# A change to a kernel

A Trainium2 kernel in raw Bass. Each change is traced through the code before it is run; then its result is given, and at the end why.

## The inputs

From the reference program:

~~~python
D_MODEL = 1024
BATCH = 1
SEQ = 1024
DEPTH = 1
SSD_HEADS = 8
SSD_HEAD_DIM = 64
SSD_INNER = SSD_HEADS * SSD_HEAD_DIM
SSD_GROUPS = 2
SSD_STATE = 128
SSD_CONV = 4
SSD_CHUNK = 128
SSD_XBC = SSD_INNER + 2 * SSD_GROUPS * SSD_STATE
DT_MIN = 0.001
DT_MAX = 0.1
MLA_HEADS = 8
MLA_NOPE = 64
MLA_ROPE = 32
MLA_QK = MLA_NOPE + MLA_ROPE
MLA_V = 64
MLA_Q_RANK = 256
MLA_KV_RANK = 128
MLA_INNER = MLA_HEADS * MLA_V
ROPE_THETA = 10000.0
ATTN_BLOCK = 128
MAX_POS_OFFSET = 4096
D_MIX = SSD_INNER + MLA_INNER
IN_SPLITS = (SSD_INNER, SSD_XBC, SSD_HEADS, MLA_Q_RANK, MLA_KV_RANK, MLA_ROPE)
D_IN_PROJ = sum(IN_SPLITS)
MOE_GROUPS = 4
MOE_EXPERTS_PER_GROUP = 8
MOE_EXPERTS = MOE_GROUPS * MOE_EXPERTS_PER_GROUP
MOE_TOP_K = 2
MOE_FF = 256
N_MOD = 6
EPS = 1e-6
kernel_name = "hymba_ssd_mla_hmoe_block"
~~~

The reference program's inputs, by name, type and shape:

~~~text
x: float32 [1, 1024, 1024]
c: float32 [1, 1024]
positions: int32 [1, 1024]
ada_w: float32 [1, 1024, 6144]
ada_b: float32 [1, 6144]
pre_norm_mix: float32 [1, 1024]
post_norm_mix: float32 [1, 1024]
pre_norm_ffn: float32 [1, 1024]
post_norm_ffn: float32 [1, 1024]
w_in: float32 [1, 1024, 1960]
conv_w: float32 [1, 4, 1024]
conv_b: float32 [1, 1024]
dt_bias: float32 [1, 8]
a_log: float32 [1, 8]
d_skip: float32 [1, 8]
ssd_norm: float32 [1, 512]
q_norm: float32 [1, 256]
w_uq: float32 [1, 256, 8, 96]
kv_norm: float32 [1, 128]
w_ukv: float32 [1, 128, 8, 128]
mla_out_norm: float32 [1, 512]
w_out: float32 [1, 1024, 1024]
w_group_router: float32 [1, 1024, 4]
b_group_router: float32 [1, 4]
w_expert_router: float32 [1, 1024, 32]
b_expert_router: float32 [1, 4, 8]
w_gate: float32 [1, 32, 1024, 256]
w_up: float32 [1, 32, 1024, 256]
w_down: float32 [1, 32, 256, 1024]
~~~

## The kernel

This version passes the check below. Parts that the changes do not touch are left out, as marked.

~~~python
import math
from contextlib import ExitStack
import numpy as np
import concourse.bass as bass
from concourse import mybir
F32 = mybir.dt.float32
BF16 = mybir.dt.bfloat16
I32 = mybir.dt.int32
ALU = mybir.AluOpType
ACT = mybir.ActivationFunctionType
AX_X = mybir.AxisListType.X
P = 128
# ... lines 13 to 18 left out
def hybrid_block(nc, x, c, positions, ada_w, ada_b, pre_norm_mix, post_norm_mix, pre_norm_ffn,
# ... lines 20 to 22 left out
    _, T, D = x.shape
    NT = T // P
# ... lines 25 to 38 left out
    HR = ROPE // 2
    QC = RQ // P
    REST = H + RQ + RKV + ROPE
    NG, EPG = b_expert_router.shape[1:]
    E = NG * EPG
# ... lines 44 to 46 left out
    HALF = 512
# ... lines 48 to 50 left out
    with ctx:
        def sem(name):
            return ctx.enter_context(nc.semaphore(name))
        at = [(nc.sbuf_base + 31) // 32 * 32]
# ... lines 55 to 60 left out
        ones = keep("ones", [P, P])
        tri = keep("tri", [P, P])
        tri_lt = keep("tri_lt", [P, P])
        iota_row = keep("iota_row", [P, P])
# ... lines 65 to 69 left out
        B2 = keep("B2", [P, D])
# ... lines 71 to 76 left out
        FRONT = at[0]
# ... lines 78 to 103 left out
        HT = P // 2
        RING = 6
        NTILE = (E + 2 * T // HT) // 2
        assert 2 * NTILE <= P
        idx_i = keep("idx_i", [P, NTILE], I32)
        dst_i = keep("dst_i", [P, NTILE], I32)
        v_tab = keep("v_tab", [P, 2, NT])
# ... lines 111 to 114 left out
        REGION = at[0]
        def place(name, off, shape, dt=F32):
            return nc.alloc_sbuf_tensor_at(name, shape, dt, offset=REGION + off)
        W_IN_B = KC * w_in.shape[2] * 4
        R_A = 0
# ... lines 120 to 122 left out
        R_U = R_Z + NT * IN_SSD * 4
        LAT = REST - H
        R_S = R_U + NT * LAT * 4
        R_END = R_S + 24576
# ... lines 127 to 143 left out
        junk = place("junk", R_END, [P, D])
# ... lines 145 to 181 left out
        cat_T = [place(f"cat_T{i}", o, [P, KC, P]) for i, o in enumerate((R_A + 90112, R_S))]
        h2 = [big(f"h2_{i}", R_U + 4096 * i) for i in range(2)]
        x2 = [big(f"x2_{i}", R_S + 4096 * (i + 1)) for i in range(2)]
        y_sc = big("y_sc", R_S + 12288)
        h2_rows = nc.dram_tensor("h2_rows", [T, D], F32).ap()
        y_rows = nc.dram_tensor("y_rows", [2 * T, D], F32).ap()
        x2_rows = nc.dram_tensor("x2_rows", [T, D], F32).ap()
        w_r = place("w_r", SLIM + 14 * 256, [P, KC, NG + E])
        fold = place("fold", R_U + 4096, [P, KC, P])
        fold_r = place("fold_r", R_U + 4096, [P, KC, NG + E])
        LANE = HT
        front = lambda name, off, shape: nc.alloc_sbuf_tensor_at(name, shape, F32, offset=FRONT + off)
        logits = front("logits", 0, [P, NT, NG + E])
# ... lines 195 to 201 stand in the diff
        rank, high, lane = (front(f"rank{i}", 3904 + 64 * i, [P, 2, NT]) for i in range(3))
# ... lines 203 to 210 stand in the diff
        picked = place("picked", R_S + 20480, [P, 2, NT, E])
# ... lines 212 to 221 stand in the diff
        assert len(W_OFF) == RING and all(o % 32 == 0 for o in W_OFF) and E * 4 == 128
        UNIT = 8
# ... lines 224 to 229 left out
        xg_T = [nc.alloc_sbuf_tensor_at(f"xg_T{i}", [P, KC, P], F32, offset=SPENT + 4096 * i) for i in range(2)]
        y_e = [place(f"y_e{i}", R_A + 24576 + 4096 * i, [P, D]) for i in range(2)]
        near_gu = place("near_gu", R_RT, [P, 2, KC * FF])
        near_dn = [nc.alloc_sbuf_tensor_at(f"near_dn{i}", [P, D], F32, offset=o) for i, o in enumerate((SPENT + 8192, FRONT))]
# ... lines 234 to 243 left out
        PS = ctx.enter_context(nc.psum_tensor("PS", [P, 8, HALF], F32))
        BANK = [PS[:, i, :] for i in range(8)]
        def on_pe(t):
            return sum(1 for v in PE_TILES if v < t)
        def pe_sum(t):
            n = PE_TILES.index(t) % 4 * 2
            return PS[:, n:n + 2, :].rearrange("p a n -> p (a n)")
        NAMES = """c_loaded small_loaded masks_made x_loaded0 x_loaded1 x_loaded2 x_loaded3 x_loaded4 x_loaded5 x_loaded6 x_loaded7
# ... lines 252 to 259 left out
            ssd_diag ssd_off ssd_state ssd_cbm ssd_arg ssd_xd ssd_xsk ssd_m ssd_y1 ssd_prev ssd_b ssd_exp
            ssd_xds ssd_prevd ssd_y ssd_offr fold_pool fold_pe fold_dve w_out_loaded ssd_ysum y_sq_done cat_done catT_done catT_act catT_dve yo_done
            yo_sq y_out x_res_loaded0 x_res_loaded1 x2_done x2_sq h2_half h2_done h2_stored0 h2_stored1 h2T_done
            h2T_act h2T_dve lg_done lg_read w_r_loaded rt_both w_loaded0 w_loaded1 w_loaded2 w_loaded3 w_loaded4 w_loaded5 pool_step dve_step""".split()
        S = {n: sem(n) for n in NAMES}
# ... lines 265 to 271 stand in the diff
            hT_dve unit_done unit_act unit_dve z_done z_read rest_done rest_read conv_done conv_silu consts_T
            consts_read kpe_step kpe_spread cn_done cT_done cT_read rope_step kn_done kn_act kn_dve qn_done qn_act qn_dve
            kpeT_done kpe_act kpe_dve kpe_copied pad_zeroed qpe_done qpeT_done qpe_act qpe_dve v_done v_read w_up_loaded trig_done c_sq_done angle_done""".split()
        S.update({new: S[old] for new, old in zip(LATE, EARLY, strict=False)})
        assert len(LATE) <= len(EARLY)
# ... lines 277 to 293 left out
        QUAD = NT // 2
# ... lines 295 to 309 left out
        def _(sp):
# ... lines 311 to 357 left out
            sp.dma_start(w_r[:, :, 0:NG], w_group_router[0].rearrange("(p k) n -> p k n", k=KC)).then_inc(S["w_r_loaded"], 16)
            sp.dma_start(w_r[:, :, NG:], w_expert_router[0].rearrange("(p k) n -> p k n", k=KC)).then_inc(S["w_r_loaded"], 16)
# ... lines 360 to 368 left out
        def _(pool):
            def link(ins):
                pool_steps[0] += 1
                ins.then_inc(S["pool_step"], 1)
                pool.wait_ge(S["pool_step"], pool_steps[0])
# ... lines 374 to 417 left out
            pool.tensor_tensor(f(dt_abs), f(dt_abs), f(dt_x), ALU.subtract).then_inc(S["dt_pos"], 1)
# ... lines 419 to 451 left out
        def _(act):
# ... lines 453 to 493 left out
            act.dma_start(rb_row[:, 0:NG], rows(b_group_router[0])).then_inc(S["small_loaded"], 16)
            act.dma_start(rb_row[:, NG:], rows(b_expert_router[0].rearrange("g e -> (g e)"))).then_inc(S["small_loaded"], 16)
# ... lines 496 to 583 left out
        def _(dve):
            step = step_dve
            def mark(ins):
                step[0] += 1
                ins.then_inc(S["dve_step"], 1)
                return step[0]
            def link(ins):
                dve.wait_ge(S["dve_step"], mark(ins))
# ... lines 592 to 599 left out
            def ada_chunk(n):
# ... lines 601 to 603 left out
                if k == 0:
                    if part > 1:
                        dve.wait_ge(S["mod_summed"], 4 * (part - 1))
                    ins = dve.tensor_scalar(acc[:, :], buf[:, :], c_act[:, 0:1], None, ALU.mult)
                else:
                    ins = dve.scalar_tensor_tensor(acc[:, :], buf[:, :], c_act[:, k:k + 1], acc[:, :],
                                                   ALU.mult, ALU.add)
                ins.then_inc(S["ada_step"], 1)
# ... lines 612 to 662 left out
            wide = [P, NT, HR]
# ... lines 664 to 678 left out
            def mod_rows(part):
                dve.wait_ge(S["rows_loaded"], 48)
                first, second = ((G1, B2), (A2, G2))[part - 1]
                for q in range(4):
# ... lines 683 to 685 left out
                    if part == 1 and q >= 2:
                        ins = dve.tensor_copy(o, b)
                    elif part == 2 and q < 2:
                        ins = dve.scalar_tensor_tensor(o, b, 1.0, o, ALU.add, ALU.mult)
                    else:
                        ins = dve.tensor_tensor(o, b, o, ALU.mult)
                    ins.then_inc(S["mod_rows_ready"], 1)
# ... lines 693 to 710 left out
            def conv(ct):
# ... lines 712 to 719 left out
                for j in range(PAD):
                    ins = dve.scalar_tensor_tensor(o, xbc[:, ct, j:j + T], w(j), o, ALU.mult, ALU.add)
                    if j < PAD - 1:
                        link(ins)
                ins.then_inc(S["conv_done"], 1)
# ... lines 725 to 743 left out
            def rotate(x1, x2, cs, sn, o1, o2, tmp, step, before):
# ... lines 745 to 747 left out
                dve.wait_ge(step, before + 4)
                dve.tensor_tensor(o1, tmp[0], tmp[1], ALU.subtract).then_inc(step, 1)
# ... lines 750 to 790 left out
            for st in range(UNITS + 5):
# ... lines 792 to 802 left out
                for q in range(GROUPS):
# ... lines 804 to 809 left out
                    if st == last_unit(q) + 5:
                        p, t0 = q // 2, (1 - q % 2) * QUAD
# ... lines 812 to 1055 left out
        def by_head(v, n):
            return v.unsqueeze(2).to_broadcast([P, v.shape[1], n])
# ... lines 1058 to 1062 left out
        def load_gate_up(eng, e, r):
            eng.dma_start(w_gu[r][:, 0, :, :], wg_v[e]).then_inc(S[f"w_loaded{r}"], 16)
            eng.dma_start(w_gu[r][:, 1, :, :], wu_v[e]).then_inc(S[f"w_loaded{r}"], 16)
        def load_down(eng, e, r):
            eng.dma_start(w_dn[r][:, :, :], wd_v[e]).then_inc(S[f"w_loaded{r}"], 16)
        def load_expert(eng, e, r):
            load_gate_up(eng, e, r)
# ... lines 1070 to 1075 stand in the diff
                                    bass.IndirectOffsetOnAxis(ap=idx_i[:, n:n + 1], axis=0),
                                    bounds_check=T - 1, oob_is_err=False).then_inc(S[f"xg_loaded{n % 2}"], 16)
        def steps(eng, run):
            eng.wait_ge(S["pairs_made"], 1)
            n_steps = eng.snap(eng.value_load(free_i[0:1, E - 1:E], min_val=1, max_val=NTILE))
            run(0, STEPS)
            with eng.If(n_steps > STEPS):
                run(STEPS, NTILE)
        def slot_of(eng, m):
            a = eng.value_load(pair_i[m:m + 1, 0:1], min_val=0, max_val=max(W_OFF) // (4 * UNIT))
# ... lines 1086 to 1091 stand in the diff
                def load_x(t):
                    if t >= 2:
                        sp.wait_ge(S["h2_half"], t - 1)
                        sp.wait_ge(S["h2T_done"], t - 1)
                        sp.wait_ge(S[f"x2_stored{t % 2}"], 16 * (t // 2))
                    sp.dma_start(x2[t % 2][:, :], x[0, t * P:(t + 1) * P, :]).then_inc(S[f"x_res_loaded{t % 2}"], 16)
                sp.dma_start(w_out_sb[:, :, :], w_out[0].rearrange("(p k) n -> p k n", k=KC)).then_inc(S["w_out_loaded"], 16)
# ... lines 1099 to 1104 stand in the diff
                    sp.dma_start(h2_rows[t * P:(t + 1) * P, :], h2[t % 2][:, :]).then_inc(S[f"h2_stored{t % 2}"], 16)
                    if t + 2 < NT:
                        load_x(t + 2)
                    if t == NT - 3:
                        sp.wait_ge(S["ssd_y"], NT)
                        load_expert(sp, 0, 0)
                        sp.wait_ge(S["cat_done"], NT)
                        load_expert(sp, 1, 1)
                        load_expert(sp, 2, 2)
                    if t == NT - 2:
# ... lines 1115 to 1126 stand in the diff
                def last_step(e):
# ... lines 1128 to 1133 stand in the diff
                    landed(e - 2)
                    used = last_step(e - RING)
# ... lines 1136 to 1138 left out
                    load_gate_up(sp, e, r)
                    sp.wait_ge(S["dn_done"], used)
                    load_down(sp, e, r)
                landed(E - 2)
                landed(E - 1)
                used = last_step(E - RING + 2)
# ... lines 1145 to 1156 left out
            def _(pool):
# ... lines 1158 to 1171 left out
                def gated_y(ch):
                    y = y_part[ch % 2][:, :]
                    pool.wait_ge(S["ssd_y1"], ch + 1)
                    pool.wait_ge(S["ssd_xsk"], ch + 1)
# ... lines 1176 to 1178 left out
                for t in range(-3, NT):
                    if tile(t):
                        inverse_root(pool, 5, t, S["yo_sq"], t + 1, 1, "rstd_yo")
# ... lines 1182 to 1184 left out
                        decayed(t + 3)
                    if tile(t + 2):
# ... lines 1187 to 1195 stand in the diff
                    pool.wait_ge(S[f"h2_stored{u}"], 16 * NT // 2)
                pool.wait_ge(S["idx_read"], 1)
                gather(pool, 0)
# ... lines 1199 to 1204 stand in the diff
                                            y_e[b][:, :], None,
                                            bounds_check=2 * T - 1, oob_is_err=False).then_inc(S[f"ye_stored{b}"], 16)
                def run(lo, hi):
                    for n in range(lo, hi):
# ... lines 1209 to 1211 left out
                        if n >= lo + 3:
                            scatter(n - 3)
                    for n in range(hi - 3, hi):
                        scatter(n)
                    for b in range(2):
                        pool.wait_ge(S[f"ye_stored{b}"], 16 * len(range(b, hi, 2)))
# ... lines 1218 to 1222 left out
            def _(pe):
# ... lines 1224 to 1226 left out
                pe.matmul(BANK[7][:, 0:NH], ones[:, :], adt_f, start=True, stop=True).then_inc(S["cums_done"], 1)
                pe.wait_ge(S["fold_pool"], 1)
                pe.matmul(BANK[5][:, 0:NG + E], ones[:, :], fold_r[:, 0, :], start=True, stop=True).then_inc(S["fold_pe"], 1)
                def busy(bank, n):
                    for _ in range(n):
                        pe.matmul(BANK[bank][:, 0:P], ident[:, :], ones[:, :], start=True, stop=True)
# ... lines 1233 to 1242 left out
                def turned(ch):
# ... lines 1244 to 1248 left out
                    if ch:
                        pe.wait_ge(S["ssd_b"], ch)
                        pe.wait_ge(S["ssd_cbm"], ch)
# ... lines 1252 to 1257 left out
                def states(ch):
# ... lines 1259 to 1265 left out
                    if ch < NT - 1:
                        pe.wait_ge(S["ssd_b"], ch + 1)
                        pe.wait_ge(S["ssd_xsk"], ch + 1)
# ... lines 1269 to 1296 left out
                def project(t, m0, m1):
                    for m in range(m0, m1):
                        j, k = m // KC, m % KC
# ... lines 1300 to 1310 stand in the diff
                def h2_T_of(t):
                    pe.wait_ge(S["x2_done"], t + 1)
# ... lines 1313 to 1319 left out
                def route(t):
                    pe.wait_ge(S["h2T_act"], t + 1)
                    pe.wait_ge(S["h2T_dve"], t + 1)
                    for k in range(KC):
                        last = pe.matmul(BANK[4][:, 0:NG + E], h2_T[:, k, :], w_r[:, k, :], start=(k == 0), stop=(k == KC - 1))
                    last.then_inc(S["lg_done"], 1)
                for t in range(-3, NT):
# ... lines 1327 to 1364 left out
                    if 0 <= t < NT - 2:
                        h2_T_of(t)
# ... lines 1367 to 1394 stand in the diff
                    for k in range(KC // 2) if lower else range(KC // 2, KC):
                        last = pe.transpose(BANK[k // 4][:, k % 4 * P:(k % 4 + 1) * P], x_g[n % 2][:, k::KC], ident[:, :])
# ... lines 1397 to 1399 left out
                def gate_up(n, w):
# ... lines 1401 to 1409 left out
                    for s_ in range(2):
# ... lines 1411 to 1417 left out
                        last.then_inc(S["gu_done" if s_ else "gate_done"], 1)
# ... lines 1419 to 1470 left out
            def _(act):
# ... lines 1472 to 1475 left out
                def b_of(ch):
# ... lines 1477 to 1479 left out
                    act.activation(b_tok[ch % 2][:, :], BANK[1][:, 0:G * P], ACT.Copy).then_inc(S["ssd_b"], 1)
# ... lines 1481 to 1484 left out
                def y_squares(t):
# ... lines 1486 to 1489 left out
                    act.activation(junk[:, 0:INNER], y_mla[:, t, :], ACT.Square, scale=INNER ** -0.5,
# ... lines 1491 to 1493 left out
                    act.activation(junk[:, 0:IN_SSD], zs[:, t, :], ACT.Square, scale=IN_SSD ** -0.5,
                                   accum_out=stat[:, 3, t:t + 1]).then_inc(S["y_sq_done"], 1)
                def cat_half(t):
                    act.wait_ge(S["catT_done"], t + 1)
                    if t >= 2:
                        act.wait_ge(S["yo_done"], t - 1)
                    for k in range(KC // 2):
                        last = act.activation(cat_T[t % 2][:, k, :], BANK[4][:, k * P:(k + 1) * P], ACT.Copy, scale=cat_gain[:, k:k + 1])
                    last.then_inc(S["catT_act"], 1)
                def out_square(t):
                    act.wait_ge(S["yo_done"], t + 1)
# ... lines 1505 to 1511 stand in the diff
                    act.wait_ge(S["yo_sq"], t + 1)
                    act.wait_ge(S["y_sq_done"], min(2 * (t + 3), 2 * NT))
                    act.activation(junk[:, :], x2[t % 2][:, :], ACT.Square, scale=D ** -0.5,
                                   accum_out=stat[:, 6, t:t + 1]).then_inc(S["x2_sq"], 1)
                def h2T_half(t):
                    act.wait_ge(S["h2T_done"], t + 1)
                    if t:
                        act.wait_ge(S["lg_done"], t)
                    act.activation(h2_T[:, 0:KC // 2, :], BANK[4].rearrange("p (k n) -> p k n", n=P), ACT.Copy)\
                        .then_inc(S["h2T_act"], 1)
# ... lines 1522 to 1541 left out
                act.wait_ge(S["route_act"], 1)
                act.activation(g_ex[:, :, :], g_ex[:, :, :], ACT.Exp).then_inc(S["router_exp"], 1)
                act.wait_ge(S["route_act"], 2)
                act.activation(e2[:, :], e2[:, :], ACT.Exp).then_inc(S["router_exp"], 1)
# ... lines 1546 to 1552 left out
                def silu(n):
                    b = n % 2
                    act.wait_ge(S["gate_done"], n + 1)
# ... lines 1556 to 1612 left out
            def _(dve):
                def link(ins):
                    step_dve[0] += 1
                    ins.then_inc(S["dve_step"], 1)
                    dve.wait_ge(S["dve_step"], step_dve[0])
# ... lines 1618 to 1623 left out
                dve.tensor_tensor(flat(dec_out), flat(tot), flat(acs), ALU.subtract).then_inc(S["cums_read"], 1)
                dve.wait_ge(S["fold_pe"], 1)
                dve.tensor_tensor(rb_row[:, :], BANK[5][:, 0:NG + E], rb_row[:, :], ALU.add).then_inc(S["fold_dve"], 1)
# ... lines 1627 to 1633 left out
                def xsk_of(ch):
                    if ch >= 2:
                        dve.wait_ge(S["ssd_ysum"], ch - 1)
                    dve.tensor_tensor(heads(xsk[ch % 2][:, :]), heads(BANK[0]), by_head(dsk[:, :], HD), ALU.mult)\
                        .then_inc(S["ssd_xsk"], 1)
                def cb_of(ch):
                    dve.wait_ge(S["ssd_b"], ch + 1)
                    dve.tensor_tensor(cb[ch % 2][:, :, :], BANK[1][:, G * P:2 * G * P].rearrange("p (g l) -> p g l", g=G),
                                      tri[:, :].unsqueeze(1).to_broadcast([P, G, P]), ALU.mult).then_inc(S["ssd_cbm"], 1)
# ... lines 1643 to 1648 left out
                def masked(ch, g):
                    if g == 0:
                        dve.wait_ge(S["ssd_cbm"], ch + 1)
# ... lines 1652 to 1663 left out
                def state_of(ch):
                    dve.wait_ge(S["ssd_state"], ch + 1)
                    if ch:
                        dve.wait_ge(S["ssd_prevd"], ch)
                        dve.wait_ge(S["ssd_off"], ch)
                        ins = dve.tensor_tensor(state[:, :], BANK[0], state_d[:, :], ALU.add)
                    else:
                        ins = dve.tensor_copy(state[:, :], BANK[0])
                    ins.then_inc(S["ssd_prev"], 1)
                def y_diag(ch):
                    y = y_part[ch % 2][:, :]
                    dve.wait_ge(S["ssd_diag"], ch + 1)
                    if ch:
                        dve.wait_ge(S["ssd_offr"], ch)
                        ins = dve.tensor_tensor(y, BANK[3], y, ALU.add)
                    else:
                        ins = dve.tensor_copy(y, BANK[3])
                    ins.then_inc(S["ssd_y1"], 1)
                def joined(t):
                    dve.wait_ge(S["rstd_y"], t + 1)
# ... lines 1684 to 1688 left out
                def cat_half(t):
                    dve.wait_ge(S["catT_done"], t + 1)
                    if t >= 2:
                        dve.wait_ge(S["yo_done"], t - 1)
                    dve.tensor_tensor(cat_T[t % 2][:, KC // 2:, :], BANK[5].rearrange("p (k n) -> p k n", n=P),
                                      cat_gain[:, KC // 2:].unsqueeze(2).to_broadcast([P, KC // 2, P]), ALU.mult)\
# ... lines 1695 to 1701 stand in the diff
                    dve.wait_ge(S["y_out"], t + 1)
                    dve.wait_ge(S[f"x_res_loaded{t % 2}"], 16 * (t // 2 + 1))
                    dve.tensor_tensor(x2[t % 2][:, :], y_sc[:, :], x2[t % 2][:, :], ALU.add).then_inc(S["x2_done"], 1)
                def h2_of(t):
                    dve.wait_ge(S["rstd_x2"], t + 1)
                    if t >= 2:
# ... lines 1708 to 1716 stand in the diff
                        dve.wait_ge(S["lg_done"], t)
                    dve.tensor_copy(h2_T[:, KC // 2:, :], BANK[5].rearrange("p (k n) -> p k n", n=P))\
                        .then_inc(S["h2T_dve"], 1)
                def logits_of(t):
                    dve.wait_ge(S["lg_done"], t + 1)
                    dve.wait_ge(S["rstd_x2"], t + 1)
                    dve.scalar_tensor_tensor(logits[:, t, :], BANK[4][:, 0:NG + E], rstd[:, 6, t:t + 1], rb_row[:, :], ALU.mult, ALU.add)\
                        .then_inc(S["lg_read"], 1)
                def choose(t):
                    dve.wait_ge(S["lg_read"], t + 1)
                    lg = logits[:, t, 0:NG]
                    link(dve.tensor_reduce(g_max[:, t:t + 1], lg, AX_X, ALU.max))
                    link(dve.scalar_tensor_tensor(g_code[:, :], lg, g_max[:, t:t + 1], rev[:, 0:NG], ALU.is_equal, ALU.mult))
# ... lines 1730 to 1733 left out
                    link(dve.max(top8[:, t, :], lm[:, :]))
                    link(dve.max_index(at8[:, :], top8[:, t, :], lm[:, :]))
                    link(dve.tensor_copy(cand[:, 0:2], at8[:, 0:2]))
                    for j in range(2):
                        ins = dve.tensor_scalar(picked[:, j, t, :], iota_row[:, 0:E], cand[:, j:j + 1], None, ALU.is_equal)
                    link(ins)
                    ins = dve.tensor_tensor(both[:, t, :], picked[:, 0, t, :], picked[:, 1, t, :], ALU.add)
                    if t < NT - 1:
                        link(ins)
                        ins = dve.tensor_tensor(before[:, t + 1, :], before[:, t, :], both[:, t, :], ALU.add)
                    ins.then_inc(S["rt_both"], 1)
                def own_rank(t0, t1, b):
                    n = t1 - t0
                    rk = BANK[b][:, 0:n * E].rearrange("p (t e) -> p t e", e=E)
                    for j in range(2):
# ... lines 1749 to 1770 stand in the diff
                        y_diag(t + 2)
                    if tile(t + 3):
                        xd_of(t + 3)
                    if t == -1:
# ... lines 1775 to 1786 stand in the diff
                        arg_of(t + 3, 0)
                        cb_of(t + 3)
# ... lines 1789 to 1796 stand in the diff
                    if tile(t + 2) and t >= -1:
                        cat_half(t + 2)
# ... lines 1799 to 1806 left out
                    if t == -1:
                        dve.memset(before[:, 0, :], 0.0)
                        for j in range(2):
                            dve.tensor_scalar(v_tab[:, j, :], tok_id[:, :], 2.0, float(1 + j), ALU.mult, ALU.add)
                        dve.tensor_scalar(rev[:, :], iota_row[:, 0:E], -1.0, 64.0, ALU.mult, ALU.add).then_inc(S["rev_made"], 1)
                    if 1 <= t < NT - 1:
# ... lines 1813 to 1855 stand in the diff
                link(ins)
                link(dve.tensor_scalar(upto, incl, tok_id[:, 0:1], None, ALU.is_le))
                link(dve.tensor_reduce(he_f, upto, AX_X, ALU.add))
                link(dve.tensor_scalar(he_f, he_f, float(E - 1), None, ALU.min))
                link(dve.scalar_tensor_tensor(off_hit, iota_row[:, 0:E], he_f, off_row, ALU.is_equal, ALU.mult))
                link(dve.tensor_reduce(off_f, off_hit, AX_X, ALU.add))
# ... lines 1862 to 1865 left out
                dve.wait_ge(S["h2_done"], NT)
                dve.tensor_scalar(free_i[:, :], free_i[:, :], 1, None, ALU.logical_shift_right).then_inc(S["pairs_made"], 1)
                dve.wait_ge(S["router_exp"], 2)
                link(dve.tensor_reduce(g_sum[:, :], g_ex[:, :, :], AX_X, ALU.add))
                link(dve.scalar_tensor_tensor(den[:, :], e2[:, :], 1.0, g_sum[:, :], ALU.add, ALU.mult))
# ... lines 1871 to 1966 left out
~~~

## The check

Each version is built for the chip and then run in the instruction-level simulator with its race detector on. The run must end, and the outputs must be finite and agree with the reference within bounds. A version can fail by a data race, a semaphore race, a deadlock, NaN or inf, wrong values, a read of memory that it has not written, or a refusal by the build. The simulator fills memory that was never written with NaN and refuses most reads of bytes that still belong to an earlier tile.

## Change 1, to the kernel above

~~~diff
--- before.py
+++ after.py
@@ -195,7 +195,7 @@
         both = front("both", 1152, [P, NT, E])
         before = front("before", 2176, [P, NT, E])
         lm, cand = (front(f"lm{i}", 3200 + 128 * i, [P, E]) for i in range(2))
-        g_max, m1, m2 = (front(f"top{i}", 3584 + 32 * i, [P, NT]) for i in range(3))
+        g_max = front("top0", 3584, [P, NT])
         code = front("code", 3680, [P, 1])
         g_code, g_mask = (front(f"g_code{i}", 3712 + 32 * i, [P, NG]) for i in range(2))
         rev = front("rev", 3776, [P, E])
@@ -203,8 +203,7 @@
         g_ex = front("g_ex", 4096, [P, NT, NG])
         g_sum, e2, den = (front(f"den{i}", 4224 + 32 * i, [P, NT]) for i in range(3))
         top8 = front("top8", 4320, [P, NT, 8])
-        at8 = nc.alloc_sbuf_tensor_at("at8", [P, 8], mybir.dt.uint32, offset=FRONT + 4320 + 256)
-        print(at[0], FRONT, REGION)
+        at8 = nc.alloc_sbuf_tensor_at("at8", [P, 8], mybir.dt.uint32, offset=FRONT + 4576)
         R_RT = R_A + 161792
         R_XG = R_RT + 16384
         lane_oh = place("lane_oh", R_S + 16384, [P, 2, NT, LANE])
@@ -212,10 +211,13 @@
         prod = place("prod", R_S + 22528, [P, 2, NT, E])
         half_oh = place("half_oh", R_S + 12288, [P, 2, NT, 2 * NTILE])
         late = lambda name, i, shape: place(name, R_S + 4096 + 128 * i, shape)
-        n_half, base_t, zero32, incl, upto, off_row, off_hit = (late(f"late{i}", i, [P, E])[:, :] for i in range(7))
+        n_half, base_t, near32, incl, upto, off_row, off_hit = (late(f"late{i}", i, [P, E])[:, :] for i in range(7))
         he_f, off_f = (late(f"he{i}", 7 + i, [P, 1])[:, :] for i in range(2))
         base_j, half_j = (late(f"base_j{i}", 9 + i, [P, 2, NT]) for i in range(2))
-        put_f = place("put_f", R_S + 4096 + 128 * 11, [P, 2, NTILE])
+        put_f = place("put_f", R_S + 4096 + 128 * 11, [P, NTILE])
+        put_i = put_f.bitcast(I32)
+        SLOT_PARTS = ((0, 0, NT), (1, 0, NT // 2), (1, NT // 2, NT))
+        assert 4 * T <= 2 ** 23 and T & (T - 1) == 0
         HID_BANK = (4, 7)
         assert FF == FC * P and FC == len(HID_BANK)
         W_OFF = [R_A + 32768, R_A + 57344, R_A + 112640, R_A + 88064, R_A, R_A + 137216]
@@ -265,7 +267,7 @@
         LATE = """tx_done tx_act tx_dve gu_done silu_done hid_done th_done th_read dn_done ye_act ye_dve ye_stored0
             ye_stored1 w_ready w_here tx_half x2_stored0 x2_stored1 x2_back near_gu_act near_gu_dve near_dn_act near_dn_dve pair_step pairs_made xg_loaded0 xg_loaded1 ya_scaled ysum_done ysum_sq o_scaled o_done o_stored yg_loaded0 yg_loaded1 yg_loaded2
             yg_loaded3 yg_loaded4 yg_loaded5 yg_loaded6 yg_loaded7 moe_stored w_diag ysum_pe
-            rstd_y rstd_yo rstd_x2 rank_early rev_made gate_done router_exp route_act ranks_done slots_done idx_done idx_read""".split()
+            rstd_y rstd_yo rstd_x2 rank_early rev_made gate_done router_exp route_act ranks_done slots_done idx_done idx_read dst_read""".split()
         EARLY = """x_loaded0 x_loaded1 win_x_loaded0 win_rest_loaded ada_loaded0 ada_loaded1 first_loaded2 ada_row_loaded
             first_loaded0 first_loaded1 first_loaded3 first_loaded4 first_loaded5 first_loaded6 first_loaded7 first_copied first_turned
             c_ready ada_step acc_ready mod1_ready mod_rows_ready mod_summed sq_done xn_done xT_done hT_act
@@ -1070,6 +1072,7 @@
             load_down(eng, e, r)
         EB = NG
         ROUND = float(2 ** 23)
+        FAR = 1.5 * ROUND
         STEPS = 23
         def gather(pool, n):
             pool.indirect_dma_start(x_g[n % 2][:, :], None, h2_rows,
@@ -1086,6 +1089,8 @@
             return ring[:, bass.ds(a, SLOT), :].rearrange("p a b -> p (a b)")
         def tile(t):
             return 0 <= t < NT
+        def out_bank(t):
+            return 0 if t == NT - 1 else 6
         with nc.Block() as block:
             @block.sync
             def _(sp):
@@ -1099,6 +1104,9 @@
                 load_x(0)
                 load_x(1)
                 for t in range(NT):
+                    if t == NT - 1:
+                        sp.wait_ge(S["yo_done"], NT)
+                        load_gate_up(sp, 4, 4)
                     sp.wait_ge(S["x2_done"], t + 1)
                     sp.dma_start(x2_rows[t * P:(t + 1) * P, :], x2[t % 2][:, :]).then_inc(S[f"x2_stored{t % 2}"], 16)
                     sp.wait_ge(S["h2_done"], t + 1)
@@ -1115,12 +1123,7 @@
                         sp.wait_ge(S["catT_done"], NT)
                         sp.wait_ge(S["yo_done"], NT - 1)
                         load_expert(sp, 3, 3)
-                sp.wait_ge(S["yo_done"], NT)
-                load_expert(sp, 4, 4)
-                sp.wait_ge(S["lg_done"], NT)
-                sp.wait_ge(S["h2_stored0"], 16 * NT // 2)
-                sp.wait_ge(S["h2_stored1"], 16 * NT // 2)
-                load_expert(sp, 5, 5)
+                load_down(sp, 4, 4)
                 def landed(e):
                     sp.wait_ge(S[f"w_loaded{e % RING}"], 3 * 16 * (e // RING + 1))
                     sp.sem_inc(S["w_ready"], 1)
@@ -1128,6 +1131,10 @@
                     return sp.value_load(free_i[0:1, e:e + 1], min_val=1, max_val=NTILE)
                 for e in range(RING - 2):
                     landed(e)
+                sp.wait_ge(S["lg_done"], NT)
+                sp.wait_ge(S["xg_loaded0"], 16)
+                sp.wait_ge(S["xg_loaded1"], 16)
+                load_expert(sp, 5, 5)
                 sp.wait_ge(S["pairs_made"], 1)
                 for e in range(RING, E):
                     r = e % RING
@@ -1187,9 +1194,6 @@
                         inverse_root(pool, 3, t + 2, S["y_sq_done"], 2 * (t + 3), 2, "rstd_y")
                     if tile(t):
                         inverse_root(pool, 6, t, S["x2_sq"], t + 1, 1, "rstd_x2")
-                    if t == NT - 1:
-                        pool.wait_ge(S["h2_half"], NT)
-                        pool.tensor_tensor(h2[t % 2][:, :], h2[t % 2][:, :], B2[:, :], ALU.add).then_inc(S["h2_done"], 1)
                     if 0 < t + 3 < NT - 1:
                         carried(t + 3)
                 for u in range(2):
@@ -1199,6 +1203,8 @@
                 gather(pool, 1)
                 def scatter(n):
                     b = n % 2
+                    if n == 0:
+                        pool.wait_ge(S["dst_read"], 1)
                     pool.wait_ge(S["ye_act"], n + 1)
                     pool.wait_ge(S["ye_dve"], n + 1)
                     pool.indirect_dma_start(y_rows, bass.IndirectOffsetOnAxis(ap=dst_i[:, n:n + 1], axis=0),
@@ -1300,11 +1306,15 @@
                         if m == 0:
                             pe.wait_ge(S["catT_act"], t + 1)
                             pe.wait_ge(S["catT_dve"], t + 1)
-                            if t:
+                            if t == NT - 1:
+                                pe.wait_ge(S["ssd_xsk"], NT)
+                                pe.wait_ge(S["ssd_b"], NT)
+                                pe.wait_ge(S["ssd_cbm"], NT)
+                            elif t:
                                 pe.wait_ge(S["y_out"], t)
                             else:
                                 pe.wait_ge(S["cums_read"], 2)
-                        last = pe.matmul(BANK[6 + j], cat_T[t % 2][:, k, :],
+                        last = pe.matmul(BANK[out_bank(t) + j], cat_T[t % 2][:, k, :],
                                          w_out_sb[:, k, j * HALF:(j + 1) * HALF], start=(k == 0), stop=(k == KC - 1))
                         if m == 2 * KC - 1:
                             last.then_inc(S["yo_done"], 1)
@@ -1367,28 +1377,29 @@
                     if tile(t + 1):
                         project(t + 1, 14, 16)
                 pe.wait_ge(S["rt_both"], NT - 1)
-                pe.matmul(BANK[1][:, 0:(NT - 1) * E], tri_lt[:, :], both[:, 0:NT - 1, :].rearrange("p t e -> p (t e)"), start=True, stop=False)
-                pe.matmul(BANK[1][:, 0:(NT - 1) * E], ones[:, :], before[:, 0:NT - 1, :].rearrange("p t e -> p (t e)"), start=False, stop=True)\
+                pe.matmul(BANK[2][:, 0:(NT - 1) * E], tri_lt[:, :], both[:, 0:NT - 1, :].rearrange("p t e -> p (t e)"), start=True, stop=False)
+                pe.matmul(BANK[2][:, 0:(NT - 1) * E], ones[:, :], before[:, 0:NT - 1, :].rearrange("p t e -> p (t e)"), start=False, stop=True)\
                     .then_inc(S["rank_early"], 1)
-                busy(2, 20)
+                pe.wait_ge(S["y_out"], NT - 1)
+                busy(7, 18)
                 h2_T_of(NT - 1)
-                busy(2, 4)
+                busy(7, 4)
                 route(NT - 1)
-                busy(2, 21)
+                busy(7, 16)
                 pe.wait_ge(S["rt_both"], NT)
                 pe.matmul(BANK[2][:, 0:E], ones[:, :], before[:, NT - 1, :], start=True, stop=False)
                 pe.matmul(BANK[2][:, 0:E], ones[:, :], both[:, NT - 1, :], start=False, stop=True)
                 pe.matmul(BANK[3][:, 0:E], tri_lt[:, :], both[:, NT - 1, :], start=True, stop=False)
                 pe.matmul(BANK[3][:, 0:E], ones[:, :], before[:, NT - 1, :], start=False, stop=True).then_inc(S["ranks_done"], 1)
                 busy(5, 24)
-                for j in range(2):
-                    pe.wait_ge(S["slots_done"], j + 1)
-                    for t in range(NT):
+                for i, (j, t0, t1) in enumerate(SLOT_PARTS):
+                    pe.wait_ge(S["slots_done"], i + 1)
+                    for t in range(t0, t1):
                         for u in range(2):
                             last = pe.matmul(BANK[6][u * LANE:(u + 1) * LANE, 0:NTILE], lane_oh[:, j, t, :], half_oh[:, j, t, u::2],
                                              start=(j == 0 and t == 0), stop=(j == 1 and t == NT - 1))
                 last.then_inc(S["idx_done"], 1)
-                busy(5, 36)
+                busy(5, 26)
                 def tokens_T(n, lower):
                     if lower:
                         pe.wait_ge(S[f"xg_loaded{n % 2}"], 16 * (n // 2 + 1))
@@ -1505,7 +1516,7 @@
                     act.wait_ge(S["y_sq_done"], min(2 * (t + 2), 2 * NT))
                     if t:
                         act.wait_ge(S["x2_sq"], t)
-                    act.activation(junk[:, :], PS[:, 6:8, :].rearrange("p a n -> p (a n)"),
+                    act.activation(junk[:, :], PS[:, out_bank(t):out_bank(t) + 2, :].rearrange("p a n -> p (a n)"),
                                    ACT.Square, scale=D ** -0.5, accum_out=stat[:, 5, t:t + 1]).then_inc(S["yo_sq"], 1)
                 def x2_square(t):
                     act.wait_ge(S["x2_done"], t + 1)
@@ -1695,7 +1706,7 @@
                         .then_inc(S["catT_dve"], 1)
                 def scaled_out(t):
                     dve.wait_ge(S["rstd_yo"], t + 1)
-                    yb = PS[:, 6:8, :].rearrange("p a n -> p (a n)")
+                    yb = PS[:, out_bank(t):out_bank(t) + 2, :].rearrange("p a n -> p (a n)")
                     dve.scalar_tensor_tensor(y_sc[:, :], yb, rstd[:, 5, t:t + 1], G1[:, :], ALU.mult, ALU.mult)\
                         .then_inc(S["y_out"], 1)
                 def x2_of(t):
@@ -1708,9 +1719,9 @@
                         dve.wait_ge(S[f"h2_stored{t % 2}"], 16 * (t // 2))
                     dve.scalar_tensor_tensor(h2[t % 2][:, :], x2[t % 2][:, :], rstd[:, 6, t:t + 1], A2[:, :], ALU.mult, ALU.mult)\
                         .then_inc(S["h2_half"], 1)
-                    if t < NT - 1:
-                        dve.wait_ge(S["h2_half"], t + 1)
-                        dve.tensor_tensor(h2[t % 2][:, :], h2[t % 2][:, :], B2[:, :], ALU.add).then_inc(S["h2_done"], 1)
+                def shifted(t):
+                    dve.wait_ge(S["h2_half"], t + 1)
+                    dve.tensor_tensor(h2[t % 2][:, :], h2[t % 2][:, :], B2[:, :], ALU.add).then_inc(S["h2_done"], 1)
                 def h2T_half(t):
                     dve.wait_ge(S["h2T_done"], t + 1)
                     if t:
@@ -1749,22 +1760,21 @@
                         ins = dve.tensor_tensor(prod[:, j, t0:t1, :], picked[:, j, t0:t1, :], rk, ALU.mult)
                     link(ins)
                     link(dve.tensor_reduce(rank[:, :, t0:t1], prod[:, :, t0:t1, :], AX_X, ALU.add))
+                def own_lane(t0, t1):
                     r, hi, lo = (v[:, :, t0:t1] for v in (rank, high, lane))
-                    link(dve.tensor_scalar(hi, r, 1.0 / HT, 0.4921875, ALU.mult, ALU.subtract))
-                    link(dve.tensor_scalar(hi, hi, 1.5 * ROUND, None, ALU.add))
-                    link(dve.tensor_scalar(lo, hi, 1.5 * ROUND, -float(HT), ALU.subtract, ALU.mult))
-                    link(dve.tensor_tensor(lo, lo, r, ALU.add))
-                def lanes(t0, t1):
-                    n = t1 - t0
+                    link(dve.tensor_scalar(hi, r, HT / 2 - 0.5, FAR * HT, ALU.subtract, ALU.add))
+                    link(dve.scalar_tensor_tensor(lo, hi, FAR * HT, r, ALU.subtract, ALU.subtract, reverse1=True))
+                EARLY_T = NT - 1
+                def lanes(j):
+                    link(dve.tensor_tensor(lane_oh[:, j, 0:EARLY_T, :], iota_row[:, 0:LANE].unsqueeze(1).to_broadcast([P, EARLY_T, LANE]),
+                                           lane[:, j, 0:EARLY_T].unsqueeze(2).to_broadcast([P, EARLY_T, LANE]), ALU.is_equal))
+                def lane_values(j):
+                    link(dve.tensor_tensor(lane_oh[:, j, 0:EARLY_T, :], lane_oh[:, j, 0:EARLY_T, :],
+                                           v_tab[:, j, 0:EARLY_T].unsqueeze(2).to_broadcast([P, EARLY_T, LANE]), ALU.mult))
+                def last_lanes(t):
                     for j in range(2):
-                        ins = dve.tensor_tensor(lane_oh[:, j, t0:t1, :], iota_row[:, 0:LANE].unsqueeze(1).to_broadcast([P, n, LANE]),
-                                                lane[:, j, t0:t1].unsqueeze(2).to_broadcast([P, n, LANE]), ALU.is_equal)
-                    link(ins)
-                def lane_values(t0, t1):
-                    n = t1 - t0
-                    for j in range(2):
-                        ins = dve.tensor_tensor(lane_oh[:, j, t0:t1, :], lane_oh[:, j, t0:t1, :],
-                                                v_tab[:, j, t0:t1].unsqueeze(2).to_broadcast([P, n, LANE]), ALU.mult)
+                        ins = dve.tensor_scalar(lane_oh[:, j, t, :], iota_row[:, 0:LANE], lane[:, j, t:t + 1], v_tab[:, j, t:t + 1],
+                                                ALU.is_equal, ALU.mult)
                     link(ins)
                 for t in range(-3, NT):
                     if tile(t + 2):
@@ -1775,12 +1785,15 @@
                         cat_half(0)
                     if t == NT - 1:
                         dve.wait_ge(S["rank_early"], 1)
-                        own_rank(0, NT - 1, 1)
+                        own_rank(0, NT - 1, 2)
                     if tile(t):
                         scaled_out(t)
                         x2_of(t)
                     if t == NT - 1:
-                        lanes(0, NT - 1)
+                        own_lane(0, NT - 1)
+                        lanes(0)
+                        h2T_half(t)
+                        lanes(1)
                     if 1 <= t < NT - 1:
                         logits_of(t - 1)
                     if tile(t + 3):
@@ -1789,8 +1802,11 @@
                         xsk_of(t + 3)
                     if tile(t + 2) and t >= -1:
                         joined(t + 2)
+                    if t == NT - 2:
+                        h2T_half(t)
                     if 0 <= t < NT - 1:
                         h2_of(t)
+                        shifted(t)
                     if tile(t + 3):
                         arg_of(t + 3, 1)
                         masked(t + 3, 0)
@@ -1813,43 +1829,43 @@
                         if t == 1:
                             dve.wait_ge(S["rev_made"], 1)
                         choose(t - 1)
-                    if tile(t):
+                    if 0 <= t < NT - 2:
                         h2T_half(t)
                     if t == NT - 2:
                         logits_of(t)
                         choose(t)
                 h2_of(NT - 1)
+                lane_values(0)
                 logits_of(NT - 1)
                 choose(NT - 1)
                 wide = lambda v, n: v[:, :].unsqueeze(2).to_broadcast([P, NT, n])
-                dve.tensor_tensor(g_ex[:, :, :], logits[:, :, 0:NG], wide(g_max, NG), ALU.subtract).then_inc(S["route_act"], 1)
-                dve.tensor_tensor(e2[:, :], top8[:, :, 1], top8[:, :, 0], ALU.subtract).then_inc(S["route_act"], 1)
-                lane_values(0, NT - 1)
+                shifted(NT - 1)
+                lane_values(1)
                 dve.wait_ge(S["x2_stored0"], 16 * NT // 2)
-                dve.memset(zero32, 0.0)
+                dve.memset(near32, -FAR)
                 dve.wait_ge(S["ranks_done"], 1)
                 link(dve.tensor_scalar(n_half, BANK[2][:, 0:E], 1.0, 1.0 / HT, ALU.max, ALU.mult))
-                link(dve.tensor_scalar(n_half, n_half, 0.49, ROUND, ALU.add, ALU.add))
-                link(dve.tensor_scalar(n_half, n_half, -ROUND, None, ALU.add))
-                link(dve.tensor_tensor_scan(incl, n_half, zero32, 0.0, ALU.add, ALU.add))
+                link(dve.tensor_scalar(n_half, n_half, 0.49, FAR, ALU.add, ALU.add))
+                link(dve.tensor_tensor_scan(incl, n_half, near32, 0.0, ALU.add, ALU.add))
                 link(dve.tensor_tensor(base_t, incl, n_half, ALU.subtract))
                 own_rank(NT - 1, NT, 3)
-                lanes(NT - 1, NT)
-                lane_values(NT - 1, NT)
+                own_lane(NT - 1, NT)
+                last_lanes(NT - 1)
                 flat2 = lambda v: v[:, :, :].rearrange("p j t -> p (j t)")
                 link(dve.tensor_tensor(prod[:, :, :, :].rearrange("p j t e -> p (j t) e"), picked[:, :, :, :].rearrange("p j t e -> p (j t) e"),
                                        base_t.unsqueeze(1).to_broadcast([P, 2 * NT, E]), ALU.mult))
                 link(dve.tensor_reduce(flat2(base_j), prod[:, :, :, :].rearrange("p j t e -> p (j t) e"), AX_X, ALU.add))
-                link(dve.scalar_tensor_tensor(flat2(half_j), flat2(high), -1.5 * ROUND, flat2(base_j), ALU.add, ALU.add))
-                for j in range(2):
-                    dve.tensor_tensor(half_oh[:, j, :, :], iota_row[:, 0:2 * NTILE].unsqueeze(1).to_broadcast([P, NT, 2 * NTILE]),
-                                      half_j[:, j, :].unsqueeze(2).to_broadcast([P, NT, 2 * NTILE]), ALU.is_equal)\
+                link(dve.scalar_tensor_tensor(flat2(half_j), flat2(high), 1.0 / HT, flat2(base_j), ALU.mult, ALU.add))
+                for j, t0, t1 in SLOT_PARTS:
+                    dve.tensor_tensor(half_oh[:, j, t0:t1, :], iota_row[:, 0:2 * NTILE].unsqueeze(1).to_broadcast([P, t1 - t0, 2 * NTILE]),
+                                      half_j[:, j, t0:t1].unsqueeze(2).to_broadcast([P, t1 - t0, 2 * NTILE]), ALU.is_equal)\
                         .then_inc(S["slots_done"], 1)
                 dve.wait_ge(S["idx_done"], 1)
-                link(dve.tensor_scalar(put_f[:, 0, :], BANK[6][:, 0:NTILE], 0.0, float(2 * T + 1), ALU.is_equal, ALU.mult))
-                link(dve.scalar_tensor_tensor(put_f[:, 1, :], BANK[6][:, 0:NTILE], -1.0, put_f[:, 0, :], ALU.add, ALU.add))
-                link(dve.tensor_copy(dst_i[:, :], put_f[:, 1, :]))
-                dve.tensor_scalar(idx_i[:, :], dst_i[:, :], 1, None, ALU.logical_shift_right).then_inc(S["idx_read"], 1)
+                link(dve.tensor_scalar(put_f[:, :], BANK[6][:, 0:NTILE], ROUND - 1.0, None, ALU.add))
+                dve.tensor_scalar(idx_i[:, :], put_i[:, :], 1, 2 * T - 1, ALU.logical_shift_right, ALU.bitwise_and).then_inc(S["idx_read"], 1)
+                dve.tensor_scalar(dst_i[:, :], put_i[:, :], 4 * T - 1, None, ALU.bitwise_and).then_inc(S["dst_read"], 1)
+                dve.tensor_tensor(g_ex[:, :, :], logits[:, :, 0:NG], wide(g_max, NG), ALU.subtract).then_inc(S["route_act"], 1)
+                dve.tensor_tensor(e2[:, :], top8[:, :, 1], top8[:, :, 0], ALU.subtract).then_inc(S["route_act"], 1)
                 dve.tensor_scalar(free_i[:, :], incl, 1.0, None, ALU.add).then_inc(S["pair_step"], 1)
                 for i, o in enumerate(W_OFF):
                     ins = dve.memset(off_row[:, i::RING], float(o // (4 * UNIT)))
~~~

### Trace

1. The hunks in order.
 - Front names: `m1`, `m2` and a `print` go; `at8` stays at FRONT+4576.
 - `zero32` becomes `near32`; `put_f` shrinks to [P, NTILE] with an I32 view `put_i`; `SLOT_PARTS` is new.
 - `dst_read` joins LATE; `FAR = 1.5 * ROUND`; `out_bank(t)` is 0 for the last tile, else 6.
 - SP: gate/up of expert 4 is issued inside iteration 7, its down part after the loop, and expert 5 after `landed(3)` with xg waits.
 - Pool: the last B2 add is removed; scatter 0 waits `dst_read`.
 - PE: the last projection goes to banks 0 and 1, `rank_early` to bank 2, fillers to bank 7, slot matmuls in three parts.
 - ACT: `out_square` reads by `out_bank`.
 - DVE: `shifted`, `own_lane`, `lanes`, `lane_values`, `last_lanes`; `h2T_half` moves; the arithmetic of base, half and index changes; the `route_act` subtractions move to the end.

2. Semaphore aliases. LATE counts 12+24+8+13 = 57 with `dst_read`; EARLY counts 8+9+10+11+13+15 = 66. The assert holds, and index 56 gives `qpe_done`. The reset lines are left out; nothing printed makes this alias differ from the others.

3. Does tile 7 in banks 0/1 meet an unfinished reader? `xsk_of` reads bank 0, `b_of` bank 1, `cb_of` bank 1. The new waits ask for `ssd_xsk`, `ssd_b`, `ssd_cbm` at 8. DVE emits xsk(7) and cb(7) at t=4. The state copy and the other DVE steps for chunk 7 either precede these or feed the gated y, without which `catT_act` 8 and `catT_dve` 8 cannot arrive. So the waits can be met and cover the visible readers. Fillers in the left-out part of the PE loop cannot be checked.

4. Readers after that: ACT `out_square(7)` reads 0:2 after `yo_done` 8; `scaled_out(7)` reads after `rstd_yo` 8, which follows `yo_sq`. The next PE writer of banks 0/1 is `tokens_T`, after `xg_loaded`, which follows `idx_read`, later on DVE than `scaled_out(7)`. `rank_early` no longer uses bank 1. Ordered.

5. Bank 2. The `rank_early` pair writes 7*32 = 224 columns, in the place where the earlier filler already wrote bank 2 with no further wait. `own_rank(0, 7, 2)` reads it after `rank_early`. The later `BANK[2][:, 0:E]` write waits `rt_both` 8, which DVE gives after that read. Bank 7 fillers wait `y_out` 7, tile 6's read of banks 6:8, and ACT's square precedes that through `rstd_yo`. Bank 6 for the slots is written later on PE. No collision.

6. Could the moved `h2T_half` block? At t=6 DVE runs `scaled_out(6)`, `x2_of(6)`, `logits_of(5)`, then `h2T_half(6)`. PE's transpose needs `x2_done` 7, already given; `lg_done` 6 comes from route(5). At t=7, x2(7) precedes `h2T_half(7)`, and PE's new wait `y_out` 7 was met in iteration 6. `logits_of(6)` also precedes. The transposes take x2, not h2, so late `h2_of` does not block. The printed waits contain no cycle.

7. h2 handoff. `shifted(t)` waits `h2_half` t+1 and increments `h2_done` on DVE for all eight tiles; Pool's increment is gone, so the total is 8 still. The `h2_done` wait before `pairs_made` is later on DVE. SP stores tile 7 after 8, and Pool gathers after both `h2_stored` reach 64. Closed.

8. SP. In iteration 7 it waits `yo_done` 8 before storing x2(7). That projection needs no SP action from iteration 7, and x2(7) was loaded in iteration 5. Expert 4 gate/up fills R_A..R_A+16384 under the same `yo_done` 8 as before. Expert 5 waits `lg_done` 8 and both xg at 16. xg implies the removed `h2_stored` waits. Gather 2 shares `xg_loaded0`, but PE's first use also waits for gather 0, so 16 is not filled by partial counts. Gather 0 needs `idx_read`, which needs `x2_stored0` and stores already issued. No loop.

9. Lane numbers. FAR*64 = 1.5*2^29 has spacing 64. r=0 gives -31.5, rounding to 0; r=63 gives 31.5, to 0; r=64 gives 32.5, to 64. `lo` is r minus the multiple by `reverse1`: 0, 63, 0. Whether the builder takes that keyword on this call is not printed; its natural meaning gives the right sign.

10. Base numbers. `n_half` is FAR+n: count 64 gives 1.49, so 1; count 65 gives 1.506, so 2. Scan: state+FAR+n-FAR, exact below 2^24. `base_t` = exclusive prefix - FAR. `high`/64 = FAR+half, so `half_j` = half+base. The picked sum has one non-zero term. `near32` is memset before linked later instructions on DVE. Exact.

11. Index bits. Value v=0 gives 8388607.0 = 0x4AFFFFFE: dst & 4095 = 4094, beyond 2047; idx after shift & 2047 = 2047, beyond 1023; both skipped as empties were. v=1 gives 0x4B000000: dst 0, idx 0. v=2048 gives dst 2047, idx 1023. The Trainium skill's DVE scalar page says raw-bit mode keeps shifts and AND exact on the 32-bit lane. `link` orders `put_f` before both readers, and `dst_read` covers scatter 0; Pool's later scatters follow.

12. Slots. Parts (0,0..8), (1,0..4), (1,4..8) give waits 1, 2, 3; start stays at j=0,t=0 for both halves, whose quadrants differ, and stop at j=1,t=7. `lane_oh` for t<7 is multiplied in `lane_values`; t=7 is written whole by `last_lanes` with two fp32 pointer scalars, legal together. v_tab dates from t=-1.

13. Late `route_act`. ACT now waits until after `idx_read`; nothing printed between needs ACT: h2T_act(7) and the squares precede. `near_dn[1]` overlays logits at FRONT, but DVE's later `link` waits cover its read of logits; the printed ACT work orders its exponentials after `route_act` 2, following both DVE reads. `near_dn` copy code is left out. top8 at FRONT+4320 is beyond that 4096-byte tile.

14. Forecast. No fault is established. The riskiest access is the last projection into banks 0 and 1, closed by `pe.wait_ge(S["ssd_xsk"], NT)` with its two companions and by the catT waits. Remaining doubt lies in unseen PE fillers, the `reverse1` and `bitcast` calls, and the near copies.

Verdict before the run: it passes the check (chance of passing: 79 in 100).

### Result

The version passed the check.

## Why change 1 passed

A near version read memory that it had not written, or went out of bounds:

~~~text
RuntimeError: Attempt to read data for sbuf tensor put_i_259 (id: 216) accessed memory that's potentially conflicting with
  - put_f_258 (line 117, 
~~~

From that version to this one:

~~~diff
--- before.py
+++ after.py
@@ -216,5 +216,5 @@
         base_j, half_j = (late(f"base_j{i}", 9 + i, [P, 2, NT]) for i in range(2))
         put_f = place("put_f", R_S + 4096 + 128 * 11, [P, NTILE])
-        put_i = place("put_i", R_S + 4096 + 128 * 11, [P, NTILE], I32)
+        put_i = put_f.bitcast(I32)
         SLOT_PARTS = ((0, 0, NT), (1, 0, NT // 2), (1, NT // 2, NT))
         assert 4 * T <= 2 ** 23 and T & (T - 1) == 0
~~~

`put_i` is where this version could most easily break. DVE writes the floats with `dve.tensor_scalar(put_f[:, :], BANK[6][:, 0:NTILE], ROUND - 1.0, None, ALU.add)`, then reads the same bits as integers in the two instructions that make `idx_i` and `dst_i`. NTILE is (32 + 32) / 2 = 32, so the buffer is 128 bytes per partition.

`put_i = put_f.bitcast(I32)` makes the integer name a view of the tensor that was written. The near version instead placed a second tensor `put_i` at `R_S + 4096 + 128 * 11`, the same offset. Its write went in under `put_f`, and the message refuses the read of `put_i_259` as potentially conflicting with `put_f_258`. That is the only differing line. The deciding rule comes from the check's text and the message: bytes belong to the tensor that wrote them, and most reads through another allocation are refused, as this one was.

The write is wrapped in `link`, so DVE waits for its completion before either read; the view does not replace that wait.

The values also hold: v = 0 gives low bits 4094 and row 2047, both out of bounds and skipped; v = 1 gives 0 and 0; v = 2048 gives 2047 and 1023. The Trainium skill's DVE scalar operand page says shifts and AND are exact on raw bits.

The trace in hindsight. The forecast was right. Step 11 carries most weight: it recounted the bit patterns and named `link` as ordering `put_f` before its readers. It did not ask whose name owns the bytes. Step 1 called `put_i` a view, and step 14 left the `bitcast` call as a doubt, but no step named the ownership risk.

Step 13 is false in one detail: it puts ACT's exponentials after `route_act` 2, but the one on `g_ex` waits only for `route_act` 1, and only the one on `e2` waits for 2. Recounted: 57 and 66 names, 224 columns, spacing 64, and the index patterns.

The pass settles, for the build and simulator, that `bitcast` and `reverse1` are accepted and that the unseen PE fillers and near copies cause no reported fault. Steps 2, 3, 13 and 14 leaned on left-out lines. The chip was not run.

To carry over. When a change reads a float buffer's bits as integers, check that the integer name is a view such as `bitcast` of the written tensor and not a second tensor placed at the same offset. Then check that a completion wait orders the write before the read.
